# A change to a kernel

A Trainium2 kernel in Tile. Each change is traced through the code before it is run; then its result is given, and at the end why.

## The inputs

From the reference program:

~~~python
D_MODEL = 1024
BATCH = 1
SEQ = 1024
DEPTH = 2
DIFF_HEADS = 4
DIFF_QK_DIM = 32
DIFF_V_DIM = 2 * DIFF_QK_DIM
ATTN_BLOCK = 128
DIL_HEADS = 6
DIL_HEAD_DIM = 64
DIL_PATTERNS = ((128, 1), (512, 4), (2048, 16))
DIL_BLOCK = 128
SSD_HEADS = 6
SSD_HEAD_DIM = 64
SSD_GROUPS = 2
SSD_HEADS_PER_GROUP = SSD_HEADS // SSD_GROUPS
SSD_STATE = 128
SSD_CONV = 4
SSD_CHUNK = 128
SSD_INNER = SSD_HEADS * SSD_HEAD_DIM
SSD_XBC = SSD_INNER + 2 * SSD_GROUPS * SSD_STATE
DIFF_WIDTH = DIFF_HEADS * DIFF_V_DIM
DIL_WIDTH = DIL_HEADS * DIL_HEAD_DIM
MIX_WIDTH = DIFF_WIDTH + DIL_WIDTH + SSD_INNER
IN_SIZES = (DIFF_HEADS * 2 * DIFF_QK_DIM, DIFF_HEADS * 2 * DIFF_QK_DIM, DIFF_WIDTH,
            DIL_WIDTH, DIL_WIDTH, DIL_WIDTH,
            SSD_INNER, SSD_XBC, SSD_HEADS)
IN_WIDTH = sum(IN_SIZES)
IN_OFFSETS = tuple(sum(IN_SIZES[:i + 1]) for i in range(len(IN_SIZES) - 1))
D_FF = 2816
FFN_CONV = 3
ROPE_THETA = 10000.0
NORM_EPS = 1e-6
_drawn_inputs = setup_inputs
def setup_inputs(seed: int = 0) -> dict:
    key = jax.random.key(seed)
    ks = jax.random.split(key, 24)
    f32 = jnp.float32
    def gain(k, n):
        return 1.0 + 0.01 * jax.random.normal(k, (DEPTH, n), f32)
    dt0 = jnp.exp(jax.random.uniform(ks[8], (DEPTH, SSD_HEADS), f32,
                                     math.log(0.001), math.log(0.1)))
    return {
        "x": jax.random.normal(ks[0], (BATCH, SEQ, D_MODEL), f32),
        "pre_mix_norm": gain(ks[1], D_MODEL),
        "w_in": jax.random.normal(ks[2], (DEPTH, D_MODEL, IN_WIDTH), f32) * D_MODEL ** -0.5,
        "diff_lambda": 0.1 * jax.random.normal(ks[3], (DEPTH, 4, DIFF_QK_DIM), f32),
        "diff_head_norm": gain(ks[4], DIFF_V_DIM),
        "ssd_conv_w": jax.random.normal(ks[5], (DEPTH, SSD_CONV, SSD_XBC), f32) * SSD_CONV ** -0.5,
        "ssd_conv_b": 0.01 * jax.random.normal(ks[6], (DEPTH, SSD_XBC), f32),
        "ssd_dt_bias": dt0 + jnp.log(-jnp.expm1(-dt0)),
        "ssd_A_log": jnp.log(jax.random.uniform(ks[9], (DEPTH, SSD_HEADS), f32, 1.0, 16.0)),
        "ssd_D": 1.0 + 0.1 * jax.random.normal(ks[10], (DEPTH, SSD_HEADS), f32),
        "ssd_norm": gain(ks[11], SSD_INNER),
        "w_out": jax.random.normal(ks[12], (DEPTH, MIX_WIDTH, D_MODEL), f32) * MIX_WIDTH ** -0.5,
        "post_mix_norm": gain(ks[13], D_MODEL),
        "pre_ffn_norm": gain(ks[14], D_MODEL),
        "ffn_up": jax.random.normal(ks[15], (DEPTH, D_MODEL, 2 * D_FF), f32) * D_MODEL ** -0.5,
        "ffn_conv_w": jax.random.normal(ks[16], (DEPTH, FFN_CONV, 2 * D_FF), f32) * FFN_CONV ** -0.5,
        "ffn_conv_b": 0.01 * jax.random.normal(ks[17], (DEPTH, 2 * D_FF), f32),
        "ffn_down": jax.random.normal(ks[18], (DEPTH, D_FF, D_MODEL), f32) * D_FF ** -0.5,
        "post_ffn_norm": gain(ks[19], D_MODEL),
    }
def setup_inputs(seed=0):
    import zlib
    import numpy as np
    out = dict(_drawn_inputs(seed))
    spreads = {}
    factors = {'pre_mix_norm': 3.067,
     'diff_head_norm': 25.078,
     'ssd_conv_b': 4.012,
     'ssd_norm': 15.916,
     'post_mix_norm': 4.786,
     'pre_ffn_norm': 4.646,
     'ffn_conv_b': 4.694,
     'post_ffn_norm': 20.382,
     'ssd_D': 4.628}
    for name, (base, spread) in spreads.items():
        noise = np.random.default_rng([zlib.crc32(name.encode()), seed]).standard_normal(out[name].shape)
        drawn = base * np.exp(spread * noise) if base else spread * noise
        out[name] = __import__('jax').numpy.asarray(drawn.astype(out[name].dtype))
    for name, factor in factors.items():
        out[name] = (out[name] * factor).astype(out[name].dtype)
    return out
~~~

## The kernel

This version passes the check below. Parts that the changes do not touch are left out, as marked.

~~~python
import math
from contextlib import ExitStack
from itertools import chain
import numpy as np
import concourse.bass as bass
import concourse.tile as tile
from concourse import mybir
from concourse._compat import with_exitstack
F32 = mybir.dt.float32
F32R = mybir.dt.float32r
AF = mybir.ActivationFunctionType
ALU = mybir.AluOpType
AX = mybir.AxisListType
PSUM = bass.MemoryType.PSUM
DRAM = bass.MemoryType.DRAM
NL = 2
S = 1024
DM = 1024
KT = 8
H = 512
NFF = 22
GROUPS = [(0, 5), (5, 5), (10, 4), (14, 4), (18, 4)]
EPS = 1e-6
FIRST = 6
def weave(dense, nd, mixer, nm):
    done = 0
    for i, _ in enumerate(dense):
        want = min(nm, (i + 1) * nm // nd)
        while done < want:
            next(mixer, None)
            done += 1
    while done < nm:
        next(mixer, None)
        done += 1
IN_ORDER = (
# ... lines 36 to 39 left out
IN_IDX = {n: i for i, n in enumerate(IN_ORDER)}
# ... lines 41 to 67 left out
C_GPRE, C_GFFN, C_GOUT = 0, 8, 16
C_SSD = 24
C_D = C_SSD + 35
C_FFN = C_D + 3
C_TOT = C_FFN + 176
K_ID, K_TRI, K_GT, K_ONE, K_SEL, K_MD, K_ML = 0, 128, 256, 384, 512, 640, 640 + 1024
K_TOT = 640 + 2048
@with_exitstack
def body(ctx, tc, x_in, win, wdt, wout, wup, wdn, cst, gains, dtb, alog, lamp, kst, rope, out):
    nc = tc.nc
    P = 128
    cp = ctx.enter_context(tc.tile_pool(name="cp", bufs=1))
    sp = ctx.enter_context(tc.tile_pool(name="sp", bufs=2))
    ps = ctx.enter_context(tc.tile_pool(name="ps", bufs=2, space=PSUM))
    dp = ctx.enter_context(tc.tile_pool(name="dp", bufs=2, space=DRAM))
    V, A, G, T_, Y = nc.vector, nc.scalar, nc.gpsimd, nc.tensor, nc.sync
    kc = cp.tile([P, K_TOT], F32, name="kc")
    Y.dma_start(kc[:], kst)
    ident = kc[:, K_ID:K_ID + P]
    tri = kc[:, K_TRI:K_TRI + P]
    gts = kc[:, K_GT:K_GT + P]
    ones = kc[:, K_ONE:K_ONE + P]
    sel = kc[:, K_SEL:K_SEL + 8]
    mhalf = kc[:, K_SEL + 8:K_SEL + 16]
    epst = kc[:, K_SEL + 16:K_SEL + 17]
    mdiff = kc[:, K_MD:K_MD + 1024]
    mdil = kc[:, K_ML:K_ML + 1024]
    def acc():
        return ps.tile([P, H], F32, tag="acc", bufs=3, name="acc")
    def big():
        return ps.tile([P, 1024], F32, tag="big", bufs=1, name="big")
    def tr():
        return ps.tile([P, H], F32, tag="tr", bufs=2, name="tr")
    def t2(tag="t2", bufs=4, dt=F32, n=H):
        return sp.tile([P, n], dt, tag=tag, bufs=bufs, name=tag)
    def t4():
        return sp.tile([P, 1024], F32, tag="t4", bufs=3, name="t4")
    def tiny(n=4):
        return sp.tile([P, 8], F32, tag="tiny", bufs=24, name="tiny")
    def fr(ap):
        return ap.bitcast(F32)
    def rstd(ssq, n, scale, eps):
        m = sp.tile([P, 8], F32, tag="rs_m", bufs=4, name="rs_m")
        r = sp.tile([P, 8], F32, tag="rs_r", bufs=4, name="rs_r")
        q = sp.tile([P, 8], F32, tag="rs_q", bufs=4, name="rs_q")
        G.tensor_scalar(m[:, :n], ssq, scale, eps, op0=ALU.mult, op1=ALU.add)
        G.tensor_tensor(r[:, :n], m[:, :n], mhalf[:, :n], op=ALU.pow)
        G.tensor_tensor(q[:, :n], r[:, :n], r[:, :n], op=ALU.mult)
        G.tensor_tensor(q[:, :n], q[:, :n], m[:, :n], op=ALU.mult)
        G.tensor_scalar(q[:, :n], q[:, :n], -0.5, 1.5, op0=ALU.mult, op1=ALU.add)
        G.tensor_tensor(r[:, :n], r[:, :n], q[:, :n], op=ALU.mult)
        return r
    XD = [[dp.tile([P, DM], F32, tag=f"x{t}", name=f"xd{t}") for t in range(8)] for _ in range(1)]
    xsrc = [x_in[t] for t in range(8)]
    def wsplit(src, nk):
        raw = sp.tile([P, KT * P], F32, tag="wr", bufs=2, name="wr")
        Y.dma_start(raw[:, :nk * P], src)
        hi = sp.tile([P, KT * P], F32R, tag="wh", bufs=2, name="wh")
        lo = sp.tile([P, KT * P], F32R, tag="wl", bufs=2, name="wl")
        G.tensor_scalar(hi[:, :nk * P], raw[:, :nk * P], 1.0, 0.0, op0=ALU.mult, op1=ALU.add)
        V.tensor_tensor(lo[:, :nk * P], raw[:, :nk * P], fr(hi[:, :nk * P]), op=ALU.subtract)
        return hi, lo
    def mm3(a, hi, lo, rhs, nk):
        for k in range(nk):
            xh, xl = rhs[k]
            w = slice(k * P, (k + 1) * P)
            T_.matmul(a[:], hi[:, w], xh, start=(k == 0), stop=False)
            T_.matmul(a[:], hi[:, w], xl, start=False, stop=False)
            T_.matmul(a[:], lo[:, w], xh, start=False, stop=(k == nk - 1))
    def act_pair():
        return (sp.tile([P, KT, H], F32R, tag="act", bufs=4, name="ah"),
                sp.tile([P, KT, H], F32R, tag="act", bufs=4, name="al"))
    def rhs_of(pair):
        return [(pair[0][:, k], pair[1][:, k]) for k in range(KT)]
    def load_gain(l, i):
        g = sp.tile([P, DM], F32, tag="gb", bufs=2, name="gb")
        Y.dma_start(g[:], gains[l, i])
        return g
    def pre_tile(t, xt, gb, pair):
        i = t % 4
        r = t4()
        ssq = tiny()
        A.activation(r[:], xt[:], AF.Square, accum_out=ssq[:, 0:1])
        rs = rstd(ssq[:, 0:1], 1, 1.0 / DM, EPS)
        V.scalar_tensor_tensor(r[:], xt[:], rs[:, 0:1], gb[:], op0=ALU.mult, op1=ALU.mult)
        hi, lo = pair
        tk = slice(i * P, (i + 1) * P)
        for q in range(2):
            p = tr()
            for k in range(4):
                c = q * 4 + k
                T_.transpose(p[:, k * P:(k + 1) * P], r[:, c * P:(c + 1) * P], ident)
            d = slice(q * 4, q * 4 + 4)
            pv = p[:].rearrange("p (k t) -> p k t", k=4)
            A.activation(hi[:, d, tk], pv, AF.Copy)
            V.tensor_tensor(lo[:, d, tk], pv, fr(hi[:, d, tk]), op=ALU.subtract)
    def pre(T, gb, pair):
        for i in range(4):
            t = 4 * T + i
            xt = t4()
            Y.dma_start(xt[:], xsrc[t])
            pre_tile(t, xt, gb, pair)
            yield
    def post(T, fT, gb, last, gb2=None, pair=None):
        for i in range(4):
            t = 4 * T + i
            p = big()
            for k in range(KT):
                T_.transpose(p[:, k * P:(k + 1) * P], fT[:, k, i * P:(i + 1) * P], ident)
            xt = t4()
            Y.dma_start(xt[:], xsrc[t])
            r = t4()
            ssq = tiny()
            A.activation(r[:], p[:], AF.Square, accum_out=ssq[:, 0:1])
            rs = rstd(ssq[:, 0:1], 1, 1.0 / DM, EPS)
            V.scalar_tensor_tensor(r[:], p[:], rs[:, 0:1], gb[:], op0=ALU.mult, op1=ALU.mult)
            V.tensor_tensor(xt[:], xt[:], r[:], op=ALU.add)
            if last:
                Y.dma_start(out[t], xt[:])
            else:
                xd = dp.tile([P, DM], F32, tag=f"x{t}", name=f"xd{t}")
                Y.dma_start(xd[:], xt[:])
                xsrc[t] = xd[:]
            if pair is not None:
                pre_tile(t, xt, gb2, pair)
            yield
    def run(*gens):
        for g in gens:
            for _ in g:
                pass
    for l in range(NL):
        lam_init = 0.8 - 0.6 * math.exp(-0.3 * l)
        cs = sp.tile([P, C_TOT], F32, tag="cs", bufs=1, name="cs")
        Y.dma_start(cs[:], cst[l])
        sw = cs[:, C_SSD:C_SSD + 35].rearrange("p (j c) -> p j c", j=7)
        fw = cs[:, C_FFN:C_FFN + 176].rearrange("p (j c) -> p j c", j=44)
        V.tensor_scalar(cs[:, C_SSD:C_SSD + 35], cs[:, C_SSD:C_SSD + 35], 0.5, None, op0=ALU.mult)
        V.tensor_scalar(cs[:, C_FFN:C_FFN + 88], cs[:, C_FFN:C_FFN + 88], 0.5, None, op0=ALU.mult)
        V.tensor_scalar(cs[:, C_GOUT:C_GOUT + 2], cs[:, C_GOUT:C_GOUT + 2], 1.0 - lam_init, None, op0=ALU.mult)
        dD = sp.tile([P, 3, P], F32, tag="dD", bufs=1, name="dD")
        for j in range(3):
            V.tensor_scalar(dD[:, j], ident, cs[:, C_D + j:C_D + j + 1], None, op0=ALU.mult)
        sm = sp.tile([P, 256], F32, tag="sm", bufs=1, name="sm")
        Y.dma_start(sm[:, 0:24], dtb[l])
        Y.dma_start(sm[:, 24:48], alog[l])
        Y.dma_start(sm[:, 48:176], lamp[l])
        nA = sp.tile([P, 24], F32, tag="nA", bufs=1, name="nA")
        A.activation(nA[:], sm[:, 24:48], AF.Exp)
        V.tensor_scalar(nA[:], nA[:], -1.0, None, op0=ALU.mult)
        lt = sp.tile([P, 72], F32, tag="lt", bufs=1, name="lt")
# ... lines 218 to 224 left out
        wd = sp.tile([P, KT, 12], F32R, tag="wd", bufs=1, name="wd")
        wdr = sp.tile([P, KT, 6], F32, tag="wdr", bufs=1, name="wdr")
# ... lines 227 to 229 left out
        def dt_(shape, tag):
            return dp.tile(shape, F32, tag=tag, name=tag)
        DQ = [dt_([8, 64, H], f"DQ{T}") for T in range(2)]
        DK = [dt_([8, 64, H], f"DK{T}") for T in range(2)]
        LQ = [dt_([4, P, H], f"LQ{T}") for T in range(2)]
        LK = [dt_([4, P, H], f"LK{T}") for T in range(2)]
        MX = [dt_([4, P, H], f"MX{T}") for T in range(2)]
        VD = [[dt_([P, 4, P], f"VD{j}_{T}") for T in range(2)] for j in range(5)]
        CX = [dt_([4, P, 10, P], f"CX{T}") for T in range(2)]
        MT = [[dt_([P, H], f"MT{j}_{T}") for T in range(2)] for j in range(8)]
        hT = [None, None]
        cstate = sp.tile([P, 7, 4], F32, tag="cst", bufs=1, name="cstate")
        ustate = sp.tile([P, 44, 2], F32, tag="ust", bufs=1, name="ustate")
        ropeT = {}
        def tables(T, kind):
            c = t2("g", 14)
            s = t2("g", 14)
            Y.dma_start(c[:], rope[2 * kind, :, T * H:(T + 1) * H])
            Y.dma_start(s[:], rope[2 * kind + 1, :, T * H:(T + 1) * H])
            return c, s
        pend = {}
        def conv(a, u, taps, w, state, T):
            n = taps - 1
            A.activation(u[:], a[:], AF.Identity, scale=w[:, n:n + 1], bias=w[:, taps:taps + 1])
            for d in range(1, taps):
                V.scalar_tensor_tensor(u[:, d:], a[:, :H - d], w[:, n - d:n - d + 1], u[:, d:],
                                       op0=ALU.mult, op1=ALU.add)
            if T == 0:
                V.tensor_copy(state, a[:, H - n:H])
            else:
                for d in range(1, taps):
                    V.scalar_tensor_tensor(u[:, 0:d], state[:, n - d:n], w[:, n - d:n - d + 1], u[:, 0:d],
                                           op0=ALU.mult, op1=ALU.add)
        def in_evac(name, T, a):
# ... lines 264 to 289 left out
            else:
# ... lines 291 to 315 left out
                for i, tl in enumerate(tiles):
                    if kind[0] == "d":
                        D = (DQ if kind == "dq" else DK)[T]
                        Y.dma_start(D[:, i * 16:(i + 1) * 16, :], fr(tl[:]))
                    else:
                        D = {"lq": LQ, "lk": LK, "mx": MX}[kind][T]
                        Y.dma_start(D[:, i * 32:(i + 1) * 32, :], fr(tl[:]))
        def in_unit(name, Ts):
            hi, lo = wsplit(win[l, IN_IDX[name]], KT)
            for T in Ts:
                a = acc()
                mm3(a, hi, lo, rhs_of(hT[T]), KT)
                in_evac(name, T, a)
        dtv = [None, None]
        def dt_unit(T):
            a = acc()
            r = rhs_of(hT[T])
            for k in range(KT):
                T_.matmul(a[:12], wd[:, k, :], r[k][0], start=(k == 0), stop=False)
                T_.matmul(a[:6], wd[:, k, 0:6], r[k][1], start=False, stop=(k == KT - 1))
            d = t2("cv", 4)
            A.activation(d[:12], a[:12], AF.Copy)
            p = tr()
            for c in range(4):
                T_.matmul(p[:, c * 6:c * 6 + 6], d[:12, c * P:(c + 1) * P], sel[:12, 0:6], start=(c == 0), stop=(c == 3))
            w = sp.tile([P, 8, 24], F32, tag="dtw", bufs=1, name="dtw")
            v = sp.tile([P, 24 * 5], F32, tag=f"dtv{T}", bufs=1, name="dtv")
            b = [w[:, i] for i in range(8)]
            V.tensor_tensor(b[0], p[:, 0:24], sm[:, 0:24], op=ALU.add)
            V.tensor_scalar(b[1], b[0], -1.0, None, op0=ALU.mult)
            V.tensor_tensor(b[1], b[0], b[1], op=ALU.min)
            A.activation(b[1], b[1], AF.Exp)
            V.tensor_scalar(b[2], b[1], 2.0, None, op0=ALU.add)
            V.reciprocal(b[2], b[2])
            V.tensor_tensor(b[1], b[1], b[2], op=ALU.mult)
            V.tensor_tensor(b[2], b[1], b[1], op=ALU.mult)
            V.tensor_scalar(b[3], b[2], 1.0 / 17, None, op0=ALU.mult)
            for c in (15, 13, 11, 9, 7, 5, 3):
                V.scalar_tensor_tensor(b[3], b[3], 1.0 / c, b[2], op0=ALU.add, op1=ALU.mult)
            V.scalar_tensor_tensor(b[3], b[3], 1.0, b[1], op0=ALU.add, op1=ALU.mult)
            V.tensor_scalar(b[0], b[0], 0.0, None, op0=ALU.max)
            V.scalar_tensor_tensor(v[:, 0:24], b[3], 2.0, b[0], op0=ALU.mult, op1=ALU.add)
            V.tensor_tensor(v[:, 24:48], v[:, 0:24], nA[:], op=ALU.mult)
            p = tr()
            for i, m in enumerate((tri, gts, ones)):
                T_.matmul(p[:, i * 24:(i + 1) * 24], m, v[:, 24:48], start=(i == 0), stop=(i == 2))
            A.activation(v[:, 48:120], p[:, 0:72], AF.Exp)
            dtv[T] = v
        prev = [None]
        def ssd(T):
            v = dtv[T]
            def col(kind, c):
                return v[:, kind * 24 + c * 6:kind * 24 + c * 6 + 6]
            def b6(ap, n):
                return ap.unsqueeze(2).to_broadcast([P, 6, n])
            for c in range(4):
                cxa = sp.tile([P, 8, P], F32, tag="K", bufs=4, name="cxa")
                cxz = sp.tile([P, 4, P], F32, tag="Q", bufs=3, name="cxz")
                Y.dma_start(cxa[:, 0:7], CX[T][c, :, 0:7])
                Y.dma_start(cxz[:, 0:3], CX[T][c, :, 7:10])
                cx = cxa
                at = t2("P", 4, n=1024)
                G.tensor_tensor(at[:, :768].rearrange("p (h s) -> p h s", h=6),
                                tri.unsqueeze(1).to_broadcast([P, 6, P]), b6(col(1, c), P), op=ALU.mult)
                tx = tr()
                for j in range(3):
                    T_.transpose(tx[:, j * P:(j + 1) * P], cx[:, j], ident)
                xdt = sp.tile([P, 2, 512], F32, tag="PT", bufs=2, name="xdt")
                V.tensor_tensor(xdt[:, 0, :384].rearrange("p (h d) -> p h d", h=6),
                                tx[:, :384].rearrange("p (h d) -> p h d", h=6), b6(col(0, c), 64), op=ALU.mult)
                G.tensor_tensor(xdt[:, 1, :384].rearrange("p (h d) -> p h d", h=6),
                                xdt[:, 0, :384].rearrange("p (h d) -> p h d", h=6), b6(col(3, c), 64), op=ALU.mult)
                tb = tr()
                for g in range(2):
                    T_.transpose(tb[:, g * P:(g + 1) * P], cx[:, 3 + g], ident)
                for g in range(2):
                    T_.matmul(tb[:, 256 + g * P:256 + (g + 1) * P], cx[:, 3 + g], cx[:, 5 + g], start=True, stop=True)
                bn = sp.tile([P, 4, 256], F32, tag="vv", bufs=1, name="bn")
                A.activation(bn[:, 0], tb[:, 0:256], AF.Copy)
                V.tensor_tensor(bn[:, 1].rearrange("p (g s) -> p g s", g=2),
                                tb[:, 256:512].rearrange("p (g s) -> p g s", g=2),
                                tri.unsqueeze(1).to_broadcast([P, 2, P]), op=ALU.mult)
                sg = big()
                T_.matmul(sg[:, 0:512], gts, at[:, 0:512], start=True, stop=True)
                T_.matmul(sg[:, 512:768], gts, at[:, 512:768], start=True, stop=True)
                yield
                L = t2("P", 4, n=1024)
                A.activation(L[:, :768], sg[:, :768], AF.Exp)
                V.tensor_tensor(L[:, :768].rearrange("p (g h s) -> p g h s", g=2, h=3),
                                L[:, :768].rearrange("p (g h s) -> p g h s", g=2, h=3),
                                bn[:, 1].rearrange("p (g s) -> p g s", g=2).unsqueeze(2).to_broadcast([P, 2, 3, P]),
                                op=ALU.mult)
                zt = tr()
                for j in range(3):
                    T_.transpose(zt[:, j * P:(j + 1) * P], cxz[:, j], ident)
                first = T == 0 and c == 0
                y = sp.tile([P, 384], F32, tag="y", bufs=2, name="y")
                if not first:
                    yo = tr()
                    for g in range(2):
                        T_.matmul(yo[:, g * 192:(g + 1) * 192], cx[:, 5 + g], prev[0][:, g * 192:(g + 1) * 192],
                                  start=(g == 0), stop=(g == 1))
                    V.tensor_tensor(y[:].rearrange("p (h d) -> p h d", h=6),
                                    yo[:, :384].rearrange("p (h d) -> p h d", h=6), b6(col(2, c), 64), op=ALU.mult)
                yield
                yd = tr()
                for j in range(3):
                    T_.matmul(yd[:, j * P:(j + 1) * P], cx[:, j], dD[:, j], start=(j == 0), stop=False)
                for h in range(6):
                    T_.matmul(yd[:, h * 64:(h + 1) * 64], L[:, h * P:(h + 1) * P], xdt[:, 0, h * 64:(h + 1) * 64],
                              start=False, stop=(h == 5))
                if first:
                    A.activation(y[:], yd[:, :384], AF.Copy)
                else:
                    V.tensor_tensor(y[:], yd[:, :384], y[:], op=ALU.add)
                V.tensor_tensor(y[:], zt[:, :384], y[:], op=ALU.mult)
                st = tr()
                for g in range(2):
                    T_.matmul(st[:, g * 192:(g + 1) * 192], bn[:, 0, g * P:(g + 1) * P], xdt[:, 1, g * 192:(g + 1) * 192],
                              start=(g == 0), stop=(g == 1))
                nv = sp.tile([P, 384], F32, tag="prev", bufs=2, name="prev")
# ... lines 437 to 445 left out
                yq = sp.tile([P, 384], F32, tag="y", bufs=2, name="yq")
# ... lines 447 to 456 left out
                mo = sp.tile([P, 384], F32, tag="y", bufs=2, name="mo")
# ... lines 458 to 460 left out
                yield
        def transpose_p(pt, p, nk):
            for b0 in range(0, nk, 4):
                n = min(4, nk - b0)
                q = tr()
                for b in range(n):
                    T_.transpose(q[:, b * P:(b + 1) * P], p[:, (b0 + b) * P:(b0 + b + 1) * P], ident)
                A.activation(pt[:, b0 * P:(b0 + n) * P], q[:, :n * P], AF.Copy)
        def loadv(j, T):
            vv = sp.tile([P, 8, P], F32, tag="vv", bufs=1, name="vv")
            for t in range(T + 1):
                Y.dma_start(vv[:, t * 4:(t + 1) * 4], VD[j][t][:])
            return vv
        def finish(j, T, on):
            p = tr()
            for i in range(4):
                T_.transpose(p[:, i * P:(i + 1) * P], on[:, i], ident)
            m = t2("cv", 4)
            A.activation(m[:], p[:], AF.Copy)
            Y.dma_start(MT[j][T][:], m[:])
        def dil(T):
            nkt = (T + 1) * 512
            for h in range(6):
                if h % 2 == 0:
                    vv = loadv(2 + h // 2, T)
                    on = sp.tile([P, 4, P], F32, tag="on", bufs=1, name="on")
                q = t2("Q", 3, F32R)
                kh = sp.tile([P, 1024], F32R, tag="K", bufs=4, name="kh")
                kl = sp.tile([P, 1024], F32R, tag="K", bufs=4, name="kl")
                Y.dma_start(fr(q[:]), LQ[T][h] if h < 4 else MX[T][h - 4])
                for t in range(T + 1):
                    src = LK[t][h] if h < 4 else MX[t][h - 2]
                    for i in range(2):
                        Y.dma_start(fr(kh[i * 64:(i + 1) * 64, t * H:(t + 1) * H]), src[0:64])
                        Y.dma_start(fr(kl[i * 64:(i + 1) * 64, t * H:(t + 1) * H]), src[64:128])
                po = ps.tile([P, 4, 64], F32, tag="po", bufs=1, name="po")
                den = tiny()
                mx = tiny()
                nm = tiny()
                for i in range(4):
                    qb = 4 * T + i
                    nk = qb + 1
                    s = big()
                    qs = q[:, i * P:(i + 1) * P]
                    for c in range(0, nk * P, H):
                        n = min(H, nk * P - c)
                        T_.matmul(s[:, c:c + n], qs, kh[:, c:c + n], start=True, stop=False)
                        T_.matmul(s[:, c:c + n], qs, kl[:, c:c + n], start=False, stop=True)
                    p = t2("P", 4, n=1024)
                    V.tensor_tensor_reduce(p[:, :nk * P], s[:, :nk * P], mdil[:, (7 - qb) * P:1024], 1.0, -1e30,
                                           ALU.add, ALU.max, mx[:, i:i + 1])
                    G.tensor_scalar(nm[:, i:i + 1], mx[:, i:i + 1], -0.125, 0.0, op0=ALU.mult, op1=ALU.add)
                    yield
                    A.activation(p[:, :nk * P], p[:, :nk * P], AF.Exp, scale=0.125, bias=nm[:, i:i + 1],
                                 accum_out=den[:, i:i + 1])
                    pt = t2("PT", 2, n=1024)
                    transpose_p(pt, p, nk)
                    yield
                    for b in range(nk):
                        T_.matmul(po[:, i], pt[:, b * P:(b + 1) * P], vv[:, b, (h % 2) * 64:(h % 2) * 64 + 64],
                                  start=(b == 0), stop=(b == nk - 1))
                    yield
                rd = tiny()
                V.reciprocal(rd[:, 0:4], den[:, 0:4])
                V.tensor_tensor(on[:, :, (h % 2) * 64:(h % 2) * 64 + 64], po[:],
                                rd[:, 0:4].unsqueeze(2).to_broadcast([P, 4, 64]), op=ALU.mult)
                if h % 2 == 1:
                    finish(2 + h // 2, T, on)
                yield
        def diff(T):
            sc = 32 ** -0.5
            for h in range(4):
                if h % 2 == 0:
                    vv = loadv(h // 2, T)
                    on = sp.tile([P, 4, P], F32, tag="on", bufs=1, name="on")
                q, k = [], []
                for m in range(2):
                    qt = t2("Q", 3, F32R)
                    kt = sp.tile([P, 1024], F32R, tag="K", bufs=4, name="kt")
                    for i in range(2):
                        Y.dma_start(fr(qt[i * 64:(i + 1) * 64, :]), DQ[T][2 * h + m])
                    for t in range(T + 1):
                        for i in range(2):
                            for r in range(2):
                                o = i * 64 + r * 32
                                Y.dma_start(fr(kt[o:o + 32, t * H:(t + 1) * H]), DK[t][2 * h + m, i * 32:i * 32 + 32])
                    q.append(qt)
                    k.append(kt)
                po = ps.tile([P, 4, 64], F32, tag="po", bufs=1, name="po")
                den = [tiny(), tiny()]
                mx = [tiny(), tiny()]
                nm = [tiny(), tiny()]
                cf = tiny()
                for i in range(4):
                    qb = 4 * T + i
                    nk = qb + 1
                    pp = []
                    for m in range(2):
                        s = big()
                        for c in range(0, nk * P, H):
                            n = min(H, nk * P - c)
                            T_.matmul(s[:, c:c + n], q[m][:, i * P:(i + 1) * P], k[m][:, c:c + n], start=True, stop=True)
                        p = t2("P", 4, n=1024)
                        V.tensor_tensor_reduce(p[:, :nk * P], s[:, :nk * P], mdiff[:, (7 - qb) * P:1024], 1.0, -1e30,
                                               ALU.add, ALU.max, mx[m][:, i:i + 1])
                        G.tensor_scalar(nm[m][:, i:i + 1], mx[m][:, i:i + 1], -sc, 0.0, op0=ALU.mult, op1=ALU.add)
                        A.activation(p[:, :nk * P], p[:, :nk * P], AF.Exp, scale=sc, bias=nm[m][:, i:i + 1],
                                     accum_out=den[m][:, i:i + 1])
                        pp.append(p)
                        yield
                    V.reciprocal(cf[:, i:i + 1], den[1][:, i:i + 1])
                    V.scalar_tensor_tensor(cf[:, i:i + 1], den[0][:, i:i + 1], nlam, cf[:, i:i + 1],
                                           op0=ALU.mult, op1=ALU.mult)
                    V.scalar_tensor_tensor(pp[0][:, :nk * P], pp[1][:, :nk * P], cf[:, i:i + 1], pp[0][:, :nk * P],
                                           op0=ALU.mult, op1=ALU.add)
                    pt = t2("PT", 2, n=1024)
                    transpose_p(pt, pp[0], nk)
                    yield
                    for b in range(nk):
                        T_.matmul(po[:, i], pt[:, b * P:(b + 1) * P], vv[:, b, (h % 2) * 64:(h % 2) * 64 + 64],
                                  start=(b == 0), stop=(b == nk - 1))
                    yield
                rd = tiny()
                V.reciprocal(rd[:, 0:4], den[0][:, 0:4])
                od = sp.tile([P, 4, 64], F32, tag="od", bufs=2, name="od")
                V.tensor_tensor(od[:], po[:], rd[:, 0:4].unsqueeze(2).to_broadcast([P, 4, 64]), op=ALU.mult)
                sq = sp.tile([P, 4, 64], F32, tag="od", bufs=2, name="sq")
                G.tensor_tensor(sq[:], od[:], od[:], op=ALU.mult)
                ssq = tiny()
                V.tensor_reduce(ssq[:, 0:4], sq[:], axis=AX.X, op=ALU.add)
                rs = rstd(ssq[:, 0:4], 4, 1.0 / 64, EPS)
                V.tensor_tensor(on[:, :, (h % 2) * 64:(h % 2) * 64 + 64], od[:],
                                rs[:, 0:4].unsqueeze(2).to_broadcast([P, 4, 64]), op=ALU.mult)
                if h % 2 == 1:
                    finish(h // 2, T, on)
                yield
        def out_load(T):
            pair = act_pair()
            for k in range(KT):
                m = t2("cv", 4)
                Y.dma_start(m[:], MT[k][T][:])
                g = cs[:, C_GOUT + k:C_GOUT + k + 1]
                A.activation(pair[0][:, k], m[:], AF.Copy, scale=g)
                V.scalar_tensor_tensor(pair[1][:, k], m[:], g, fr(pair[0][:, k]), op0=ALU.mult, op1=ALU.subtract)
            return pair
        def out_units(T, pair, oT):
            for c in range(8):
                hi, lo = wsplit(wout[l, c], KT)
                a = acc()
                mm3(a, hi, lo, rhs_of(pair), KT)
                A.activation(oT[:, c], a[:], AF.Copy)
                yield
        def up_pair(T, j, pair):
            us = []
            for q in range(2):
                jj = j + 22 * q
                hi, lo = wsplit(wup[l, jj], KT)
                a = acc()
                mm3(a, hi, lo, rhs_of(pair), KT)
                u = t2("cv", 4)
                conv(a, u, 3, fw[:, jj], ustate[:, jj], T)
                us.append(u)
                if q == 0:
                    th = t2("cv", 4)
                    A.activation(th[:], u[:], AF.Tanh)
                    V.scalar_tensor_tensor(u[:], th[:], 1.0, u[:], op0=ALU.add, op1=ALU.mult)
                    yield
            u, w = us
            V.tensor_tensor(u[:], u[:], w[:], op=ALU.mult)
            gh = t2("g", 14, F32R)
            gl = t2("g", 14, F32R)
            A.activation(gh[:], u[:], AF.Copy)
            V.tensor_tensor(gl[:], u[:], fr(gh[:]), op=ALU.subtract)
            gt[j] = (gh[:], gl[:])
            yield
        gt = {}
        def down_group(T, gi, fT):
            k0, n = GROUPS[gi]
            for c in range(8):
                hi, lo = wsplit(wdn[l, c, :, k0 * P:(k0 + n) * P], n)
                a = acc()
                mm3(a, hi, lo, [gt[k0 + k] for k in range(n)], n)
                if gi == 0:
                    A.activation(fT[:, c], a[:], AF.Copy)
                else:
                    V.tensor_tensor(fT[:, c], a[:], fT[:, c], op=ALU.add)
                yield
        def ffn(T, pair, fT):
            for gi, (k0, n) in enumerate(GROUPS):
                for j in range(k0, k0 + n):
                    yield from up_pair(T, j, pair)
                if gi < len(GROUPS) - 1:
                    yield from down_group(T, gi, fT)
        SSDC = IN_ORDER[:10]
        DILC = IN_ORDER[10:19]
        DIFC = IN_ORDER[19:]
        def units(names, Ts):
            for n in names:
                in_unit(n, Ts)
                yield
        if l == 0:
            g0 = load_gain(l, 0)
            for T in range(2):
                hT[T] = act_pair()
                run(pre(T, g0, hT[T]))
        else:
            hT[0], hT[1] = nextT
        if l == 0:
            run(units(SSDC, (0, 1)))
        else:
            run(units(SSDC[:FIRST], (0,)))
            run(units(SSDC[:FIRST], (1,)))
            run(units(SSDC[FIRST:], (0, 1)))
        dt_unit(0)
        dt_unit(1)
        weave(units(DILC, (0, 1)), 9, ssd(0), 16)
        weave(chain(units(DIFC, (0,)), units(DIFC[:2], (1,))), 8, dil(0), 78)
        weave(units(DIFC[2:], (1,)), 4, diff(0), 68)
        mix1 = chain(dil(1), diff(1), ssd(1))
        pair = out_load(0)
        oT = sp.tile([P, KT, H], F32, tag="act", bufs=4, name="oT")
        weave(out_units(0, pair, oT), 8, mix1, 10)
        g1 = load_gain(l, 1)
        g2 = load_gain(l, 2)
        hp = act_pair()
        run(post(0, oT, g1, False, g2, hp))
        fT0 = sp.tile([P, KT, H], F32, tag="act", bufs=4, name="fT")
        weave(ffn(0, hp, fT0), 44 + 32, mix1, 162 - 10)
        run(mix1)
        pair = out_load(1)
        oT = sp.tile([P, KT, H], F32, tag="act", bufs=4, name="oT")
        run(out_units(1, pair, oT))
        g1 = load_gain(l, 1)
        g2 = load_gain(l, 2)
        hp = act_pair()
        run(post(1, oT, g1, False, g2, hp))
        run(down_group(0, len(GROUPS) - 1, fT0))
        g3 = load_gain(l, 3)
        run(post(0, fT0, g3, l == NL - 1))
        fT1 = sp.tile([P, KT, H], F32, tag="act", bufs=4, name="fT")
        run(ffn(1, hp, fT1))
        if l < NL - 1:
            g0 = load_gain(l + 1, 0)
            n0 = act_pair()
            run(pre(0, g0, n0))
        run(down_group(1, len(GROUPS) - 1, fT1))
        g3 = load_gain(l, 3)
        run(post(1, fT1, g3, l == NL - 1))
        if l < NL - 1:
            n1 = act_pair()
            run(pre(1, g0, n1))
            nextT = (n0, n1)
def constants():
    i = np.arange(128)
    k = np.zeros((128, K_TOT), np.float32)
    k[:, K_ID:K_ID + 128] = np.eye(128)
    k[:, K_TRI:K_TRI + 128] = i[:, None] <= i[None, :]
    k[:, K_GT:K_GT + 128] = i[:, None] > i[None, :]
    k[:, K_ONE:K_ONE + 128] = 1.0
    k[0:6, K_SEL:K_SEL + 6] = np.eye(6)
    k[6:12, K_SEL:K_SEL + 6] = np.eye(6)
    k[:, K_SEL + 8:K_SEL + 16] = -0.5
    j = np.arange(1024)
    d = 896 + i[:, None] - j[None, :]
    k[:, K_MD:K_MD + 1024] = np.where(d >= 0, 0.0, -1e30)
    c = (d <= 128).astype(np.int64) + ((d % 4 == 0) & (d // 4 <= 128)) + ((d % 16 == 0) & (d // 16 <= 128))
    c = np.where(d >= 0, c, 0)
# ... lines 728 to 731 left out
    for f, half in enumerate((16, 32)):
# ... lines 733 to 735 left out
        r[2 * f] = np.tile(np.cos(ang).astype(np.float32), (128 // half, 1))
        r[2 * f + 1] = np.tile(np.sin(ang).astype(np.float32), (128 // half, 1))
    return k, r
def layout(i):
# ... lines 740 to 749 left out
    def chan(a):
        return a.reshape(NL, -1, 128).transpose(0, 2, 1)
    c[:, :, C_GPRE:C_GPRE + 8] = chan(f["pre_mix_norm"])
    c[:, :, C_GFFN:C_GFFN + 8] = chan(f["pre_ffn_norm"])
    c[:, :, C_GOUT:C_GOUT + 2] = chan(np.tile(f["diff_head_norm"], (1, 4)))
# ... lines 755 to 763 left out
    o["dtb"] = np.broadcast_to(np.tile(f["ssd_dt_bias"], (1, 4))[:, None, :], (NL, 128, 24))
    o["alog"] = np.broadcast_to(np.tile(f["ssd_A_log"], (1, 4))[:, None, :], (NL, 128, 24))
# ... lines 766 to 768 left out
_INS = ["x", "win", "wdt", "wout", "wup", "wdn", "cst", "gains", "dtb", "alog", "lamp", "kst", "rope"]
def kernel(**inputs):
# ... lines 771 to 775 left out
    for name in _INS:
        a = lay[name]
        arrays[f"in_{name}"] = a
        args.append(nc.dram_tensor(f"in_{name}", a.shape, mybir.dt.from_np(a.dtype), kind="ExternalInput").ap())
    out = nc.dram_tensor("out_0", (8, 128, 1024), F32, kind="ExternalOutput").ap()
# ... lines 781 to 785 left out
~~~

## The check

Each version is built for the chip and then run in the instruction-level simulator with its race detector on. The run must end, and the outputs must be finite and agree with the reference within bounds. A version can fail by a data race, a semaphore race, a deadlock, NaN or inf, wrong values, a read of memory that it has not written, or a refusal by the build. The simulator fills memory that was never written with NaN and refuses most reads of bytes that still belong to an earlier tile. Tile gives a tile its slot at its first write; tiles of one tag take their slots in the order in which the code first writes them, while other ready work may be reordered; a deadlock over slots is found when the kernel is built.

## Change 1, to the kernel above

~~~diff
--- before.py
+++ after.py
@@ -21,7 +21,8 @@
 NFF = 22
 GROUPS = [(0, 5), (5, 5), (10, 4), (14, 4), (18, 4)]
 EPS = 1e-6
-FIRST = 6
+FIRST = 10
+NLATE = 5
 def weave(dense, nd, mixer, nm):
     done = 0
     for i, _ in enumerate(dense):
@@ -94,10 +95,8 @@
     mdil = kc[:, K_ML:K_ML + 1024]
     def acc():
         return ps.tile([P, H], F32, tag="acc", bufs=3, name="acc")
-    def big():
-        return ps.tile([P, 1024], F32, tag="big", bufs=1, name="big")
-    def tr():
-        return ps.tile([P, H], F32, tag="tr", bufs=2, name="tr")
+    def tr(name="tr"):
+        return ps.tile([P, H], F32, tag="m", bufs=5, name=name)
     def t2(tag="t2", bufs=4, dt=F32, n=H):
         return sp.tile([P, n], dt, tag=tag, bufs=bufs, name=tag)
     def t4():
@@ -127,16 +126,28 @@
         G.tensor_scalar(hi[:, :nk * P], raw[:, :nk * P], 1.0, 0.0, op0=ALU.mult, op1=ALU.add)
         V.tensor_tensor(lo[:, :nk * P], raw[:, :nk * P], fr(hi[:, :nk * P]), op=ALU.subtract)
         return hi, lo
+    hold = [None]
+    lastmm = [None]
+    def queue_behind(ins, before):
+        tc.add_manual_dep(ins.ins, before.ins.name,
+                          mybir.DependencyInfo(mybir.DependencyClass.NoSync, mybir.DependencyReason.DATA),
+                          reason="issue order")
     def mm3(a, hi, lo, rhs, nk):
         for k in range(nk):
             xh, xl = rhs[k]
             w = slice(k * P, (k + 1) * P)
-            T_.matmul(a[:], hi[:, w], xh, start=(k == 0), stop=False)
+            i = T_.matmul(a[:], hi[:, w], xh, start=(k == 0), stop=False)
+            if k == 0 and hold[0] is not None:
+                queue_behind(i, hold[0])
             T_.matmul(a[:], hi[:, w], xl, start=False, stop=False)
-            T_.matmul(a[:], lo[:, w], xh, start=False, stop=(k == nk - 1))
+            i = T_.matmul(a[:], lo[:, w], xh, start=False, stop=(k == nk - 1))
+        lastmm[0] = i
     def act_pair():
         return (sp.tile([P, KT, H], F32R, tag="act", bufs=4, name="ah"),
                 sp.tile([P, KT, H], F32R, tag="act", bufs=4, name="al"))
+    def act_one(name):
+        t = sp.tile([P, KT, H], F32, tag="act", bufs=4, name=name)
+        return [t[:, k] for k in range(KT)]
     def rhs_of(pair):
         return [(pair[0][:, k], pair[1][:, k]) for k in range(KT)]
     def load_gain(l, i):
@@ -171,17 +182,23 @@
     def post(T, fT, gb, last, gb2=None, pair=None):
         for i in range(4):
             t = 4 * T + i
-            p = big()
-            for k in range(KT):
-                T_.transpose(p[:, k * P:(k + 1) * P], fT[:, k, i * P:(i + 1) * P], ident)
             xt = t4()
             Y.dma_start(xt[:], xsrc[t])
             r = t4()
             ssq = tiny()
-            A.activation(r[:], p[:], AF.Square, accum_out=ssq[:, 0:1])
+            pp = []
+            for q in range(2):
+                p = tr()
+                for k in range(4):
+                    T_.transpose(p[:, k * P:(k + 1) * P], fT[q * 4 + k][:, i * P:(i + 1) * P], ident)
+                A.activation(r[:, q * H:(q + 1) * H], p[:], AF.Square, accum_out=ssq[:, q:q + 1])
+                pp.append(p)
+            G.tensor_tensor(ssq[:, 0:1], ssq[:, 0:1], ssq[:, 1:2], op=ALU.add)
             rs = rstd(ssq[:, 0:1], 1, 1.0 / DM, EPS)
-            V.scalar_tensor_tensor(r[:], p[:], rs[:, 0:1], gb[:], op0=ALU.mult, op1=ALU.mult)
-            V.tensor_tensor(xt[:], xt[:], r[:], op=ALU.add)
+            for q in range(2):
+                d = slice(q * H, (q + 1) * H)
+                V.scalar_tensor_tensor(r[:, d], pp[q][:], rs[:, 0:1], gb[:, d], op0=ALU.mult, op1=ALU.mult)
+                G.tensor_tensor(xt[:, d], xt[:, d], r[:, d], op=ALU.add)
             if last:
                 Y.dma_start(out[t], xt[:])
             else:
@@ -395,12 +412,12 @@
                 V.tensor_tensor(bn[:, 1].rearrange("p (g s) -> p g s", g=2),
                                 tb[:, 256:512].rearrange("p (g s) -> p g s", g=2),
                                 tri.unsqueeze(1).to_broadcast([P, 2, P]), op=ALU.mult)
-                sg = big()
-                T_.matmul(sg[:, 0:512], gts, at[:, 0:512], start=True, stop=True)
-                T_.matmul(sg[:, 512:768], gts, at[:, 512:768], start=True, stop=True)
+                L = t2("P", 4, n=1024)
+                for q in range(2):
+                    sg = tr()
+                    T_.matmul(sg[:, :384], gts, at[:, q * 384:(q + 1) * 384], start=True, stop=True)
+                    A.activation(L[:, q * 384:(q + 1) * 384], sg[:, :384], AF.Exp)
                 yield
-                L = t2("P", 4, n=1024)
-                A.activation(L[:, :768], sg[:, :768], AF.Exp)
                 V.tensor_tensor(L[:, :768].rearrange("p (g h s) -> p g h s", g=2, h=3),
                                 L[:, :768].rearrange("p (g h s) -> p g h s", g=2, h=3),
                                 bn[:, 1].rearrange("p (g s) -> p g s", g=2).unsqueeze(2).to_broadcast([P, 2, 3, P]),
@@ -493,22 +510,25 @@
                     for i in range(2):
                         Y.dma_start(fr(kh[i * 64:(i + 1) * 64, t * H:(t + 1) * H]), src[0:64])
                         Y.dma_start(fr(kl[i * 64:(i + 1) * 64, t * H:(t + 1) * H]), src[64:128])
-                po = ps.tile([P, 4, 64], F32, tag="po", bufs=1, name="po")
+                po_ = tr("po")
+                po = po_[:, 0:256].rearrange("p (i d) -> p i d", i=4)
                 den = tiny()
                 mx = tiny()
                 nm = tiny()
                 for i in range(4):
                     qb = 4 * T + i
                     nk = qb + 1
-                    s = big()
                     qs = q[:, i * P:(i + 1) * P]
+                    p = t2("P", 4, n=1024)
                     for c in range(0, nk * P, H):
                         n = min(H, nk * P - c)
-                        T_.matmul(s[:, c:c + n], qs, kh[:, c:c + n], start=True, stop=False)
-                        T_.matmul(s[:, c:c + n], qs, kl[:, c:c + n], start=False, stop=True)
-                    p = t2("P", 4, n=1024)
-                    V.tensor_tensor_reduce(p[:, :nk * P], s[:, :nk * P], mdil[:, (7 - qb) * P:1024], 1.0, -1e30,
-                                           ALU.add, ALU.max, mx[:, i:i + 1])
+                        s = tr()
+                        T_.matmul(s[:, :n], qs, kh[:, c:c + n], start=True, stop=False)
+                        T_.matmul(s[:, :n], qs, kl[:, c:c + n], start=False, stop=True)
+                        o = (7 - qb) * P + c
+                        V.tensor_tensor_reduce(p[:, c:c + n], s[:, :n], mdil[:, o:o + n], 1.0,
+                                               -1e30 if c == 0 else mx[:, i:i + 1],
+                                               ALU.add, ALU.max, mx[:, i:i + 1])
                     G.tensor_scalar(nm[:, i:i + 1], mx[:, i:i + 1], -0.125, 0.0, op0=ALU.mult, op1=ALU.add)
                     yield
                     A.activation(p[:, :nk * P], p[:, :nk * P], AF.Exp, scale=0.125, bias=nm[:, i:i + 1],
@@ -522,7 +542,7 @@
                     yield
                 rd = tiny()
                 V.reciprocal(rd[:, 0:4], den[:, 0:4])
-                V.tensor_tensor(on[:, :, (h % 2) * 64:(h % 2) * 64 + 64], po[:],
+                V.tensor_tensor(on[:, :, (h % 2) * 64:(h % 2) * 64 + 64], po,
                                 rd[:, 0:4].unsqueeze(2).to_broadcast([P, 4, 64]), op=ALU.mult)
                 if h % 2 == 1:
                     finish(2 + h // 2, T, on)
@@ -546,7 +566,8 @@
                                 Y.dma_start(fr(kt[o:o + 32, t * H:(t + 1) * H]), DK[t][2 * h + m, i * 32:i * 32 + 32])
                     q.append(qt)
                     k.append(kt)
-                po = ps.tile([P, 4, 64], F32, tag="po", bufs=1, name="po")
+                po_ = tr("po")
+                po = po_[:, 0:256].rearrange("p (i d) -> p i d", i=4)
                 den = [tiny(), tiny()]
                 mx = [tiny(), tiny()]
                 nm = [tiny(), tiny()]
@@ -556,13 +577,15 @@
                     nk = qb + 1
                     pp = []
                     for m in range(2):
-                        s = big()
+                        p = t2("P", 4, n=1024)
                         for c in range(0, nk * P, H):
                             n = min(H, nk * P - c)
-                            T_.matmul(s[:, c:c + n], q[m][:, i * P:(i + 1) * P], k[m][:, c:c + n], start=True, stop=True)
-                        p = t2("P", 4, n=1024)
-                        V.tensor_tensor_reduce(p[:, :nk * P], s[:, :nk * P], mdiff[:, (7 - qb) * P:1024], 1.0, -1e30,
-                                               ALU.add, ALU.max, mx[m][:, i:i + 1])
+                            s = tr()
+                            T_.matmul(s[:, :n], q[m][:, i * P:(i + 1) * P], k[m][:, c:c + n], start=True, stop=True)
+                            o = (7 - qb) * P + c
+                            V.tensor_tensor_reduce(p[:, c:c + n], s[:, :n], mdiff[:, o:o + n], 1.0,
+                                                   -1e30 if c == 0 else mx[m][:, i:i + 1],
+                                                   ALU.add, ALU.max, mx[m][:, i:i + 1])
                         G.tensor_scalar(nm[m][:, i:i + 1], mx[m][:, i:i + 1], -sc, 0.0, op0=ALU.mult, op1=ALU.add)
                         A.activation(p[:, :nk * P], p[:, :nk * P], AF.Exp, scale=sc, bias=nm[m][:, i:i + 1],
                                      accum_out=den[m][:, i:i + 1])
@@ -583,7 +606,7 @@
                 rd = tiny()
                 V.reciprocal(rd[:, 0:4], den[0][:, 0:4])
                 od = sp.tile([P, 4, 64], F32, tag="od", bufs=2, name="od")
-                V.tensor_tensor(od[:], po[:], rd[:, 0:4].unsqueeze(2).to_broadcast([P, 4, 64]), op=ALU.mult)
+                V.tensor_tensor(od[:], po, rd[:, 0:4].unsqueeze(2).to_broadcast([P, 4, 64]), op=ALU.mult)
                 sq = sp.tile([P, 4, 64], F32, tag="od", bufs=2, name="sq")
                 G.tensor_tensor(sq[:], od[:], od[:], op=ALU.mult)
                 ssq = tiny()
@@ -608,7 +631,7 @@
                 hi, lo = wsplit(wout[l, c], KT)
                 a = acc()
                 mm3(a, hi, lo, rhs_of(pair), KT)
-                A.activation(oT[:, c], a[:], AF.Copy)
+                A.activation(oT[c], a[:], AF.Copy)
                 yield
         def up_pair(T, j, pair):
             us = []
@@ -641,9 +664,9 @@
                 a = acc()
                 mm3(a, hi, lo, [gt[k0 + k] for k in range(n)], n)
                 if gi == 0:
-                    A.activation(fT[:, c], a[:], AF.Copy)
+                    A.activation(fT[c], a[:], AF.Copy)
                 else:
-                    V.tensor_tensor(fT[:, c], a[:], fT[:, c], op=ALU.add)
+                    V.tensor_tensor(fT[c], a[:], fT[c], op=ALU.add)
                 yield
         def ffn(T, pair, fT):
             for gi, (k0, n) in enumerate(GROUPS):
@@ -673,31 +696,39 @@
             run(units(SSDC[FIRST:], (0, 1)))
         dt_unit(0)
         dt_unit(1)
-        weave(units(DILC, (0, 1)), 9, ssd(0), 16)
-        weave(chain(units(DIFC, (0,)), units(DIFC[:2], (1,))), 8, dil(0), 78)
-        weave(units(DIFC[2:], (1,)), 4, diff(0), 68)
+        dil0 = dil(0)
+        weave(units(DILC, (0,)), 9, ssd(0), 16)
+        weave(units(DIFC, (0,)), 6, dil0, 32)
+        late = ["lv0", "lv1", "lv2", "dv0", "dv1"]
+        t1 = [n for n in DILC + DIFC if n not in late]
+        weave(units(t1, (1,)), len(t1), chain(dil0, diff(0)), 46 + 68)
         mix1 = chain(dil(1), diff(1), ssd(1))
         pair = out_load(0)
-        oT = sp.tile([P, KT, H], F32, tag="act", bufs=4, name="oT")
-        weave(out_units(0, pair, oT), 8, mix1, 10)
+        oT = [t2("g", 14)[:] for _ in range(KT)]
+        run(out_units(0, pair, oT))
+        hold[0] = lastmm[0]
         g1 = load_gain(l, 1)
         g2 = load_gain(l, 2)
         hp = act_pair()
         run(post(0, oT, g1, False, g2, hp))
-        fT0 = sp.tile([P, KT, H], F32, tag="act", bufs=4, name="fT")
-        weave(ffn(0, hp, fT0), 44 + 32, mix1, 162 - 10)
+        run(units(late, (1,)))
+        hold[0] = None
+        fT0 = act_one("fT")
+        weave(ffn(0, hp, fT0), 44 + 32, mix1, 162)
         run(mix1)
         pair = out_load(1)
-        oT = sp.tile([P, KT, H], F32, tag="act", bufs=4, name="oT")
+        oT = act_one("oT")
         run(out_units(1, pair, oT))
+        hold[0] = lastmm[0]
         g1 = load_gain(l, 1)
         g2 = load_gain(l, 2)
         hp = act_pair()
         run(post(1, oT, g1, False, g2, hp))
         run(down_group(0, len(GROUPS) - 1, fT0))
+        hold[0] = None
         g3 = load_gain(l, 3)
         run(post(0, fT0, g3, l == NL - 1))
-        fT1 = sp.tile([P, KT, H], F32, tag="act", bufs=4, name="fT")
+        fT1 = act_one("fT")
         run(ffn(1, hp, fT1))
         if l < NL - 1:
             g0 = load_gain(l + 1, 0)
~~~

### Trace

**1. Hunks in order.**
- Constants: `FIRST` goes from 6 to 10, and `NLATE` is added but never read in the printed lines.
- PSUM: `big` (1 x 4 KiB), `tr` (2 banks) and `po` (1) become one tag `"m"` with 5 banks. `acc` keeps 3.
- `mm3`: a manual NoSync edge on its first matmul, from `hold`; `lastmm` records the last matmul. `act_one` returns eight APs of one `act` tile.
- `post`: two half-width PSUM tiles, two partial sums of squares, and the residual add on GpSimd.
- `ssd`: `sg` split into two tiles of 384 columns, with the exp moved before the yield.
- `dil`/`diff`: scores per 512-column chunk, the maximum chained through `mx`; `po` is a view of a `tr` tile.
- `out_units`/`down_group`: destination `oT[c]`, `fT[c]`.
- Main order: T=0 units first, then T=1 without `late`; `oT` in tag `g`; `late` after `post(0)`; `mix1` entirely in `ffn(0)`.

**2. PSUM space.** `acc` is 3 x 512 fp32 = 3 banks and `"m"` is 5 x 512 fp32 = 5 banks. The sum is 8, which the Trainium skill's PSUM page gives as the whole buffer. Every printed output slice is at most 512 columns inside one tile: `sg[:, :384]`, `s[:, :n]` with n <= 512, and `po_[:, 0:256]`.

**3. Can a held `po` block the other `"m"` tiles?** For a head in `dil`, the order of first writes is s, q (transpose), po, s, q, and so on; `po` lives until `V.tensor_tensor(on..., po, ...)`. Only one mixer runs at a time, so there is one `po` and four other banks.

At T=1, i=3, nk is 8: two `s` tiles are each freed by their reduce, then two `q` tiles by the copies. None of these waits for `po` to be freed.

Would a strict rotation over five slots wait on `po`? Slots come from a free pool. The earlier code shows the same: with two `tr` slots, `zt` stayed live while `yo` and then `yd` were taken, which a rotation could not do. In `ssd` at most two of `zt`, `yo`, `yd`, `st` need to be live at once, within five. This closes for the printed lines; `in_evac` and parts of `ssd` are left out.

**4. `po` accumulation.** For each i, `start=(b == 0)` clears the bits of the whole bank, but the blocks for smaller i are already complete and keep their data. The bank holds no other tile. Closed by `stop=(b == nk - 1)` before the next i.

**5. Chunked maximum.** At T=0, nk*P <= 512, so there is one chunk with seed -1e30.

At T=1, i=0: qb=4, nk=5, chunks at c=0 (512) and c=512 (128). The mask offset is 3*128=384, then 896, ending at 1024. That matches the old slice `(7 - qb) * P:1024`. At i=3, qb=7, the offsets are 0 and 512, ending at 1024.

The second reduce takes `mx[:, i:i+1]` as its seed and writes the same column. Is it read before it was written? The c=0 reduce wrote it. The VectorE page warns that a same-engine read after an accumulator write can be stale without a semaphore; Tile tracks that RAW and emits the wait. Within one instruction the scalar is needed before the accumulator is written out.

Is the operand legal? The skill describes [P, 1] pointer scalars, and the dtype is fp32. Whether this builder accepts one as the reduce seed is not printed; that is a residual risk. `in0` is the only tensor input in PSUM, which keeps the one-PSUM-input limit.

**6. `post`.** Each half has four transposes of `fT[q * 4 + k][:, i * P:(i + 1) * P]`. Square writes `r` halves and `ssq` columns 0 and 1; GpSimd adds them, both in SBUF. Both `p` tiles stay until the scaling reads them: two of five banks.

`xt` is loaded whole before the two half adds, and both adds precede its DMA out and `pre_tile`. In the half adds GpSimd touches `xt` and `r` only, never PSUM. Live `t4` tiles are `xt`, `r` and `pre_tile`'s `r`: three of three, and the next `xt` needs only the completed earlier ones.

**7. `ssd`.** Columns 0..383 and 384..767 of `at` give the same product by column. Both exps fill `L[:, :768]` before the multiply. In tag `P`, `at` is still first written before `L`.

**8. `act`, four slots.** hT[0] is 2 and hT[1] is 2. `out_load(0)` takes hT[0]'s slots, whose last reads are the T=0 units, all earlier. hT[1] must stay for `late`.

Does `hp` find two slots in `post(0)`, before `late`? `oT` is now in `g`, so when `out_units(0)` ends `pair` frees two, and `hp` takes them. After `late`, hT[1] goes and `fT0` takes one.

At `out_load(1)`: `fT0` 1, pair 2 (two are free once `hp` is done), `oT` 1. Then `hp` takes the pair's two, so the count is again 4. `fT1` takes a slot freed by `oT` or `fT0`. Next, `n0` takes two from `hp`, and `n1` follows `post(1)`. No cycle appears; layer 1 starts with n0 and n1, the same four.

**9. `g`, 14 slots.** `oT` needs eight. The printed `tables` calls create two tiles per (T, kind), at most eight for a layer if each is created once. Names used for rope fall in `t1`, before `oT`; the v units follow it. `post(0)` frees `oT` before `gt` grows to 10. `in_evac` is left out, so its own use of the tag cannot be counted.

**10. Generators and order.** `dil` yields 6*(4*3+1)=78, split 32 + 46. `diff` yields 4*(4*4+1)=68. The second weave takes 46+68=114, exactly the rest. `mix1` gets 162 and a later `run(mix1)`.

Do the reads follow the writes? `dil0` starts after all DILC units for T=0; `diff(0)` after all DIFC for T=0. Both read `VD[j][0]` only, since `range(T + 1)` is one trip. `dil(1)` reads `VD[j][1]` and starts in `ffn(0)`, after `run(units(late, (1,)))`. `out_load(0)` reads MT[0..7][0], written by `dil0`, `diff(0)` and `ssd(0)`, all finished.

The list lengths agree with the old counts: 9 + 6 names, minus 5, is 10. The names in `IN_ORDER` are left out; three lv and two dv units fit `loadv(2 + h // 2)` and `loadv(h // 2)`.

**11. `FIRST = 10`.** Layer 1 now runs all ten SSD units for T=0 and then T=1; `SSDC[10:]` is empty. The old code ran six that way. Per name, T=0 still precedes T=1, which `conv`'s state needs. hT[1]=n1 is traced before either.

**12. Manual edges.** `queue_behind(i, hold[0])` ties later matmuls to an earlier TensorE matmul, the last of `out_units`. "An edge to `ins` from each instruction" is the described direction of `issue_after`, and the arguments agree. Can it form a cycle? The anchor depends only on `pair`, the weights and `acc`, all earlier. Data waits still come from the tracked accesses, so a NoSync edge removes none.

**13. Weighing.** No printed line gives a race, an unwritten read or a slot cycle. The riskiest new access is `mx[:, i:i + 1]` as both seed and accumulator; the c=0 write with Tile's wait closes its value, and its acceptance by the builder is the main doubt. Next is the `act` count, closed by `oT` moving to `g`. The forecast is a pass.

Verdict before the run: it passes the check (chance of passing: 80 in 100).

### Result

The version passed the check.

## Why change 1 passed

A near version produced NaN or inf:

~~~text
NonfiniteError: VD2_0_117 has 65536 nan elements, 100%
~~~

From that version to this one:

~~~diff
--- before.py
+++ after.py
@@ -698,5 +698,6 @@
         dt_unit(1)
         dil0 = dil(0)
-        weave(chain(units(DILC, (0,)), units(DIFC, (0,))), 15, chain(ssd(0), dil0), 16 + 32)
+        weave(units(DILC, (0,)), 9, ssd(0), 16)
+        weave(units(DIFC, (0,)), 6, dil0, 32)
         late = ["lv0", "lv1", "lv2", "dv0", "dv1"]
         t1 = [n for n in DILC + DIFC if n not in late]
~~~

The easiest place to break was the trace order between the T=0 input units and `dil0`. `loadv` reads `VD[j][t]`, and Tile takes dependencies from accesses already traced, so a read traced before its write has nothing to wait for. This order comes from the code.

The passing version drains all nine dense units in `weave(units(DILC, (0,)), 9, ssd(0), 16)`. Only then does `weave(units(DIFC, (0,)), 6, dil0, 32)` advance `dil0` for the first time. `VD[2..4][0]`, `LQ[0]`, `LK[0]` and `MX[0]` are therefore written first.

The near version wove 15 units against `chain(ssd(0), dil0)` with 48 steps. After five units `want` is 5*48//15 = 16, which uses up the 16 steps given to `ssd(0)`. After the sixth it is 19, so the 17th `next` enters `dil0` with three DILC units still untraced. Head 0 calls `loadv(2 + h // 2, T)`, which reads `VD[2][0]`.

The message names `VD2_0_117` with 65536 NaN elements, 100%. That is the whole `[P, 4, P]` tile: 128*4*128 = 65536. Likely the lv0 unit was among the three untraced; `IN_ORDER` is left out, so its place is inferred from the message.

On a chip. No chip run of this version is shown, and a pass in the simulator leaves that open.

The trace in hindsight. The forecast was right, and step 10 decided it: "`dil0` starts after all DILC units for T=0". Step 13 ranked the `mx` seed as the main risk instead; the near run shows that the unit order was a real one.

Step 8 is loose at "`n0` takes two from `hp`": `fT1` takes only one of the slots freed by `oT` and `fT0`, so one slot is already free and `n0` needs just one from `hp`. Its "two are free once `hp` is done" at `out_load(1)` is short by one: `fT0` holds one of four, so three are free, for the pair and `oT`. The conclusion stands.

Recounts hold: 6*13 = 78, 4*17 = 68, 78+68+16 = 162, 46+68 = 114. The 16 for `ssd` is the count given to `weave`: the printed lines show three yields per chunk, so the fourth must be in the left-out lines.

The pass settles that the builder accepts the pointer seed in `tensor_tensor_reduce`, and that the slots of `g`, `act` and `"m"` suffice. Steps 3, 9 and 10 leaned on left-out lines (`in_evac`, `ssd`, `IN_ORDER`).

To carry over. When generators that write DRAM tiles are woven with generators that read them, compute from the weave counts at which dense unit each reader first advances. Then check that every unit writing what it loads has been traced by that point.
